# A change to a kernel

A Trainium2 kernel in raw Bass. Each change is traced through the code before it is run; then its result is given, and at the end why.

## The inputs

From the reference program:

~~~python
D_MODEL = 1024
BATCH = 1
SEQ = 512
DEPTH = 2
MEM_LEN = 256
BRANCH_WIDTH = D_MODEL // 2
N_BRANCH = 4
RWKV_HEAD_DIM = 64
RWKV_HEADS = BRANCH_WIDTH // RWKV_HEAD_DIM
RWKV_LORA = 64
RWKV_GN_EPS = 64e-5
MLA_NOPE = 64
MLA_ROPE = 32
MLA_V = 64
MLA_HEADS = BRANCH_WIDTH // MLA_V
MLA_Q_LORA = 3 * D_MODEL // 8
MLA_KV_LORA = D_MODEL // 4
ROPE_THETA = 10000.0
Q_BLOCK = 128
CONV_KERNEL = 31
XATTN_HEADS = 4
XATTN_HEAD_DIM = BRANCH_WIDTH // XATTN_HEADS
DEEPNORM_ALPHA = (2.0 * DEPTH) ** 0.25
DEEPNORM_BETA = (8.0 * DEPTH) ** -0.25
LN_EPS = 1e-5
RMS_EPS = 1e-6
MASK_VALUE = -1e30
RWKV_SHIFT_COLS = 3 * BRANCH_WIDTH + 2 * RWKV_LORA
SPLIT_SIZES = (
    RWKV_SHIFT_COLS, BRANCH_WIDTH,
    MLA_Q_LORA, MLA_KV_LORA, MLA_ROPE, BRANCH_WIDTH,
    2 * BRANCH_WIDTH, BRANCH_WIDTH,
    BRANCH_WIDTH, BRANCH_WIDTH,
    N_BRANCH * D_MODEL,
)
SPLIT_POINTS = tuple(int(s) for s in np.cumsum(SPLIT_SIZES)[:-1])
IN_COLS = int(sum(SPLIT_SIZES))
GRID_W = 64
def setup_inputs(seed=0):
    out = dict(first_inputs(seed))
    for name, value in second_inputs(seed + 1).items():
        if name != "x":
            out[name + "_2"] = value
    return out
def setup_inputs(seed=0):
    import zlib
    import numpy as np
    out = dict(_drawn_inputs(seed))
    spreads = {}
    factors = {'mem': 6.332,
     'b_gate': 8.0,
     'rwkv_w2': 8.0,
     'rwkv_a0': 8.0,
     'rwkv_a2': 2.762,
     'rwkv_k_k': 8.0,
     'rwkv_k_a': 8.0,
     'rwkv_lnx_g': 8.0,
     'rwkv_lnx_b': 8.0,
     'mla_q_norm': 8.0,
     'mla_w_uq': 5.014,
     'mla_kv_norm': 8.0,
     'mla_w_ukv': 3.745,
     'conv_b': 8.0,
     'conv_ln_g': 8.0,
     'conv_ln_b': 8.0,
     'xattn_w_mem_kv': 6.093,
     'ctx_2': 2.781,
     'b_ada_2': 2.886,
     'g_mix_2': 5.601,
     'g_ffn_2': 3.141,
     'q_gain_2': 8.0,
     'k_gain_2': 8.0,
     'pool_scale_2': 6.845}
    for name, (base, spread) in spreads.items():
        noise = np.random.default_rng([zlib.crc32(name.encode()), seed]).standard_normal(out[name].shape)
        drawn = base * np.exp(spread * noise) if base else spread * noise
        out[name] = __import__('jax').numpy.asarray(drawn.astype(out[name].dtype))
    for name, factor in factors.items():
        out[name] = (out[name] * factor).astype(out[name].dtype)
    return out
~~~

## The kernel

This version passes the check below. Parts that the changes do not touch are left out, as marked.

~~~python
from contextlib import ExitStack
import numpy as np
import concourse.bass as bass
from concourse import mybir
from concourse.alu_op_type import AluOpType as ALU
F32 = mybir.dt.float32
I32 = mybir.dt.int32
F32R = mybir.dt.float32r
ACT = mybir.ActivationFunctionType
AX_X = mybir.AxisListType.X
P = 128
T = 512
D = 1024
DK = D // P
W = 512
WT = W // P
NB = 4
LAYERS = 2
MEM = 256
CTX = 256
# ... lines 21 to 33 left out
for _name, _n in (("b_gate", 32), ("mu", 13), ("w0", 4), ("a0", 4), ("k_k", 4), ("k_a", 4), ("r_k", 4),
                  ("lnx_g", 4), ("lnx_b", 4), ("q_norm", 3), ("kv_norm", 2), ("conv_b", 4),
                  ("cln_g", 4), ("cln_b", 4), ("ln_g", 8), ("ln_b", 8), ("conv_w", WT * TAPS),
# ... lines 37 to 42 left out
for _name, _n in (("ident", 128), ("head_ones", 128), ("ones", 128), ("tri", 128), ("m0", 64),
                  ("lev", 6 * 64), ("eye", 64), ("causal", 128), ("swap", 32), ("freq", 1), ("sign", 1),
# ... lines 45 to 48 left out
STAGE_CHUNKS = (("rwkv", RW_TILES), ("mla", 6 + 3 + 2), ("conv", 8), ("xattn", 4 + 8), ("gates", 16),
                ("merge", 6 * 8), ("out", 8))
FIRST = {}
_at = 0
for _name, _n in STAGE_CHUNKS:
    FIRST[_name] = _at
# ... lines 55 to 61 stand in the diff
    def __call__(self, name):
        if name not in self.of:
            self.of[name] = self.handles[len(self.of)]
        return self.of[name]
class Stream:
    def __init__(self, W, source, is_split):
        self.ring, self.highs, self.lows, self.arrived, self.used, self.hi_made, self.lo_made = W
        self.source, self.splits = source, is_split
        self.sent = self.hi_at = self.lo_at = 0
    def send(self, sp, upto):
        for n in range(self.sent, upto):
            last = n - RING
            if last in self.splits:
                sp.wait_ge(self.lo_made, self.splits.index(last) + 1)
            elif last >= 0:
                sp.wait_ge(self.used, last + 1)
            sp.dma_start(self.ring[:, n % RING, :], self.source(n)).then_inc(self.arrived[n % RING], 16)
        self.sent = max(self.sent, upto)
    def hi(self, nc, act, upto):
        for n in range(self.hi_at, upto):
            if n in self.splits:
                s = self.splits.index(n)
                self.wait(act, n)
                if s >= PARTS:
                    act.wait_ge(self.used, self.splits[s - PARTS] + 1)
                nc.scalar.activation(self.high(n), self.chunk(n), ACT.Copy).then_inc(self.hi_made, 1)
        self.hi_at = max(self.hi_at, upto)
    def lo(self, nc, pool, upto):
        for n in range(self.lo_at, upto):
            if n in self.splits:
                pool.wait_ge(self.hi_made, self.splits.index(n) + 1)
                nc.gpsimd.tensor_tensor(self.low(n), self.chunk(n), self.high(n).bitcast(F32), ALU.subtract).then_inc(self.lo_made, 1)
        self.lo_at = max(self.lo_at, upto)
    def wait(self, eng, n):
        eng.wait_ge(self.arrived[n % RING], 16 * (n // RING + 1))
    def wait_high(self, pe, n):
        pe.wait_ge(self.hi_made, self.splits.index(n) + 1)
    def wait_split(self, pe, n):
        pe.wait_ge(self.lo_made, self.splits.index(n) + 1)
    def chunk(self, n):
        return self.ring[:, n % RING, :]
    def high(self, n):
        return self.highs[:, self.splits.index(n) % PARTS, :]
    def low(self, n):
        return self.lows[:, self.splits.index(n) % PARTS, :]
def with_high(nc, ps, high, xhigh, xlow, start, mark=None):
    mm = nc.tensor.matmul(ps, high, xhigh, start=start, stop=False)
    if mark is not None:
        mm.then_inc(mark, 1)
    nc.tensor.matmul(ps, high, xlow, start=False, stop=False)
def three(nc, ps, high, low, xhigh, xlow, start, stop, mark=None):
    mm = nc.tensor.matmul(ps, high, xhigh, start=start, stop=False)
    if mark is not None:
        mm.then_inc(mark, 1)
    nc.tensor.matmul(ps, high, xlow, start=False, stop=False)
    return nc.tensor.matmul(ps, low, xhigh, start=False, stop=stop)
def tile_of(chunk, k, m=P):
    return chunk[:, k * m:(k + 1) * m]
def build(nc, A):
    with ExitStack() as ctx:
        def sb(name, shape, dt=F32):
            return ctx.enter_context(nc.sbuf_tensor(name, shape, dt))
        pools = [[nc.alloc_semaphore(f"stage{p}_{i}") for i in range(50)] for p in range(2)]
        arrived = [nc.alloc_semaphore(f"chunk_arrived{i}") for i in range(RING)]
        used = nc.alloc_semaphore("chunks_used")
# ... lines 127 to 130 left out
        PS = ctx.enter_context(nc.psum_tensor("ps", [P, 8, 512], F32))
        turn = [0]
        def stage():
            turn[0] += 1
            return Names(pools[turn[0] % 2]), pools[(turn[0] + 1) % 2]
        WR = (sb("ring", [P, RING, CW]), sb("highs", [P, PARTS, CW], F32R), sb("lows", [P, PARTS, CW], F32R),
              arrived, used, hi_made, lo_made)
        mods = sb("mods", [P, LAYERS, 96])
        XH, XL = sb("x_high", [P, DK, T], F32R)[:, :, :], sb("x_low", [P, DK, T], F32R)[:, :, :]
        with ExitStack() as one:
            first(nc, one, A, PS, XH, XL, WR, mods, stage, loaded)
        with ExitStack() as two:
            second(nc, two, A, PS, XH, XL, WR, mods, stage, constants, stored)
def clear(sp, sems):
    for s in sems:
        sp.sem_clear(s)
class Pair:
    def __init__(self, query, key, value, nkeys, out, group, diagonal=None):
        self.query, self.key, self.value = query, key, value
        self.nkeys, self.out, self.group, self.diagonal = nkeys, out, group, diagonal
# ... lines 151 to 157 stand in the diff
    lead = 1 if wide else 2
    stats = small.rearrange("p (s u) -> p s u", s=4)
    first_batch, by_act, by_dve = [0], [0], [0]
    for p in pairs:
        first_batch.append(first_batch[-1] + len(p.batches))
# ... lines 163 to 165 left out
    for i, p in enumerate(pairs):
        half = len(p.batches) // 2
        copied += [("turned_act", by_act[i] + b + 1) for b in range(half)] + [("turned_dve", by_dve[i] + b + 1) for b in range(half)]
    ends = {p.group: i for i, p in enumerate(pairs)}
    def scores(i, u):
        n = pairs[i].nkeys
# ... lines 172 to 181 left out
    with nc.Block() as block:
# ... lines 183 to 186 left out
        def _(pe):
            def make_scores(i):
                p = pairs[i]
                if i >= lead:
                    pe.wait_ge(S("probs"), 2 * (i - lead + 1))
# ... lines 192 to 208 left out
            def product(i):
# ... lines 210 to 212 left out
                if p.group >= 2:
                    pe.wait_ge(S("out"), p.group - 1)
# ... lines 215 to 218 left out
                mm.then_inc(S("product"), 1)
# ... lines 220 to 231 left out
        def _(act):
            def exponent(i):
                for u in range(2):
# ... lines 235 to 238 left out
                    nc.scalar.activation(prob(i, u), scores(i, u), ACT.Exp, scale=scale, bias=stats[:, 1, n:n + 1], accum_out=stats[:, 2, n:n + 1]).then_inc(S("probs"), 1)
            def turned_out(i):
                p = pairs[i]
                if i >= 2:
                    act.wait_ge(S("product"), i - 1)
                for b in range(len(p.batches) // 2):
                    u, kb, n = p.batches[b]
                    act.wait_ge(S("turned"), first_batch[i] + b + 1)
                    nc.scalar.activation(turned_prob(i, u, kb, n), PS[:, bank(i, b), 0:n * P], ACT.Copy).then_inc(S("turned_act"), 1)
            def finish(g):
                act.wait_ge(S("product"), ends[g] + 1)
                dst, view = results[g]
                nc.scalar.activation(dst, view(PS[:, 6 + g % 2, :]), ACT.Copy).then_inc(S("out"), 1)
            exponent(0)
            for i in range(N + 2):
                if not wide and i + 1 < N:
                    exponent(i + 1)
                if 1 <= i <= N:
# ... lines 257 to 266 stand in the diff
                    n = 2 * i + u
                    nc.gpsimd.tensor_scalar(prob(i, u), prob(i, u), stats[:, 3, n:n + 1], None, ALU.mult).then_inc(S("normed"), 1)
        @block.vector
        def _(dve):
            v = nc.vector
            def maximum(i):
                p = pairs[i]
                dve.wait_ge(S("scores"), i + 1)
                if p.diagonal is not None:
                    for u in range(2):
                        s = scores(i, u)[:, p.diagonal:p.diagonal + P]
                        v.tensor_tensor(s, s, causal, ALU.add).then_inc(S("causal"), 1)
                for u in range(2):
                    n = 2 * i + u
                    if p.diagonal is not None:
                        dve.wait_ge(S("causal"), n + 1)
                    v.tensor_reduce(stats[:, 0, n:n + 1], scores(i, u), AX_X, ALU.max).then_inc(S("max"), 1)
                    dve.wait_ge(S("max"), n + 1)
                    v.tensor_scalar(stats[:, 1, n:n + 1], stats[:, 0, n:n + 1], -scale, None, ALU.mult).then_inc(S("negmax"), 1)
            def invert(i):
                dve.wait_ge(S("probs"), 2 * i + 2)
                v.reciprocal(stats[:, 3, 2 * i:2 * i + 2], stats[:, 2, 2 * i:2 * i + 2]).then_inc(S("inverse"), 1)
            def turned_out(i):
                p = pairs[i]
                half = len(p.batches) // 2
                if i >= 2:
                    dve.wait_ge(S("product"), i - 1)
                for b in range(half, 2 * half):
# ... lines 295 to 310 stand in the diff
    xh = XH.bitcast(F32)
    used = WR[4]
    cst = sb("cst", [P, NCST])
    par = sb("par", [P, NPAR])
    oneless = sb("oneless", [P, 4])
# ... lines 316 to 322 stand in the diff
    def par_col(name, k=0):
        a = PCOL[name] + k
        return par[:, a:a + 1]
    def XT(i, n=1, w=T):
        return X[:, i * T:(i + n) * T] if n == 1 else X[:, i * T:i * T + n * w].rearrange("p (n t) -> p n t", n=n)
    ident = C("ident", P)
    S, other = stage()
    with nc.Block() as block:
        @block.sync
        def _(sp):
            for k in range(0, DK, 2):
                sp.dma_start(X[:, (4 + k) * T:(6 + k) * T], A["xT"][:, k * T:(k + 2) * T]).then_inc(S(f"x_in{k}"), 16)
                if k == 0:
                    sp.dma_start(cst[:, :], A["cst1"]).then_inc(loaded, 16)
                    sp.dma_start(X[64:96, 0:T].bitcast(I32), A["pos"].partition_broadcast(32)).then_inc(loaded, 16)
# ... lines 338 to 373 left out
        def _(act):
            for k in range(DK):
                act.wait_ge(S(f"x_in{k // 2 * 2}"), 16)
                nc.scalar.activation(XH[:, k, :], XT(4 + k), ACT.Copy).then_inc(S("x_hi"), 1)
            act.wait_ge(S("angles"), 1)
            nc.scalar.activation(rope[64:96, 0, :], X[64:96, 3 * T:4 * T], ACT.Sin).then_inc(S("sines"), 1)
            nc.scalar.activation(rope[64:96, 1, :], X[64:96, T:2 * T], ACT.Sin).then_inc(S("sines"), 1)
        @block.gpsimd
        def _(pool):
            for k in range(DK):
                pool.wait_ge(S("x_hi"), k + 1)
                nc.gpsimd.tensor_tensor(XL[:, k, :], XT(4 + k), xh[:, k, :], ALU.subtract).then_inc(S("x_lo"), 1)
    with nc.Fori(0, LAYERS) as layer:
        stream = Stream(WR, lambda n: A["w1"][bass.ds(layer, 1), n, :, :].rearrange("l p c -> p (l c)"), SPLIT1)
        def gemm(pe, bank, n, rhs, done, m=P, base=0, wait_bank=None):
            stream.wait(pe, n)
            for k in range(DK):
                mm = nc.tensor.matmul(PS[base:base + m, bank, 0:rhs.shape[2]], tile_of(stream.chunk(n), k)[:, 0:m],
                                      rhs[:, k, :], start=(k == 0), stop=(k == DK - 1))
                if k == 0 and n:
                    mm.then_inc(used, 1)
            mm.then_inc(done, 1)
        def gemm3(pe, bank, n, xh, xl, done):
            stream.wait_high(pe, n)
            for k in range(DK):
                with_high(nc, PS[:, bank, :], tile_of(stream.high(n), k), xh[:, k, :], xl[:, k, :], k == 0, used if k == 0 and n else None)
            stream.wait_split(pe, n)
            for k in range(DK):
                mm = nc.tensor.matmul(PS[:, bank, :], tile_of(stream.low(n), k), xh[:, k, :], start=False, stop=(k == DK - 1))
            mm.then_inc(done, 1)
        n0 = FIRST["rwkv"]
# ... lines 405 to 414 left out
        S, other = stage()
# ... lines 416 to 637 left out
        S, other = stage()
# ... lines 639 to 856 left out
        n0 = FIRST["mla"]
        QL, QN = XT(4, 5), XT(9, 5)
        SQ, KP, RST = XT(14, 5), XT(19), XT(20, 2)
# ... lines 860 to 862 left out
        S, other = stage()
# ... lines 864 to 887 left out
                    mm = nc.tensor.matmul(PS[:, bank, :], C("ones", P), SQ[:, t, :], start=t in (0, 3), stop=t in (2, 4))
# ... lines 889 to 1023 left out
        n0, nx, ng = FIRST["conv"], FIRST["xattn"], FIRST["gates"]
        H0 = X[:, 0:4 * (T + TAPS - 1)].rearrange("p (c t) -> p c t", c=4)
        SGM, ACC, Y0, SQ, RST = XT(5, 4), XT(9, 4), XT(13, 4), XT(17, 4), XT(21)
        QX, KX, VX = XT(22, 4), X[:, 26 * T:28 * T].rearrange("p (h t) -> p h t", h=4), XT(28, 2)
        memT = XT(44, 8, MEM)
        GNOW, GLATER = XT(30, 4), XT(34, 8)
        S, other = stage()
        with nc.Block() as block:
# ... lines 1032 to 1071 left out
                    mm = nc.tensor.matmul(PS[:, 0, :], C("ones", P), ACC[:, c, :], start=(c == 0), stop=(c == 3))
# ... lines 1073 to 1075 left out
                    mm = nc.tensor.matmul(PS[:, 1, :], C("ones", P), SQ[:, c, :], start=(c == 0), stop=(c == 3))
                mm.then_inc(S("sumsq"), 1)
            @block.scalar
            def _(act):
                a = nc.scalar
                stream.hi(nc, act, n0 + 7)
                for c in range(4):
                    act.wait_ge(S("u"), 4 + c + 1)
                    a.activation(SGM[:, c, :], PS[:, 4 + c, :], ACT.Sigmoid).then_inc(S("gate"), 1)
                    stream.hi(nc, act, n0 + 8 + c)
                for t in range(10):
# ... lines 1087 to 1090 left out
                    act.wait_ge(S("product"), t + 1)
                    dst, src = ((QX[:, t, :], PS[:, 4 + t % 4, :]) if t < 4 else (KX[:, t - 4, :], PS[:, 4 + t % 4, 0:MEM]) if t < 8
                                else (VX[:, t - 8, :], PS[:, 4 + t - 8, :]))
                    a.activation(dst, src, ACT.Copy).then_inc(S("evicted"), 1)
                stream.hi(nc, act, ng + 2)
                for t in range(16):
                    act.wait_ge(S("gate_product"), t + 1)
                    if 4 <= t < 8:
                        act.wait_ge(S("gated"), t - 3)
                    a.activation(GNOW[:, t % 4, :] if t < 8 else GLATER[:, t - 8, :], PS[:, 4 + t % 4, :], ACT.Silu).then_inc(S("silu"), 1)
                    stream.hi(nc, act, ng + min(t + 3, 16 + 1))
                for c in range(4):
                    act.wait_ge(S("centred"), c + 1)
                    a.activation(SQ[:, c, :], Y0[:, c, :], ACT.Square).then_inc(S("sq"), 1)
                act.wait_ge(S("sumsq"), 1)
                a.activation(RST, PS[:, 1, :], ACT.Ln, scale=1.0 / W, bias=C("eps", 1, 2)).then_inc(S("log"), 1)
                act.wait_ge(S("log"), 1)
                a.activation(RST, RST, ACT.Exp, scale=-0.5).then_inc(S("rstd"), 1)
                for c in range(4):
                    act.wait_ge(S("normed"), c + 1)
                    a.activation(BR[:, 8 + c, :], Y0[:, c, :], ACT.Silu, scale=par_col("cln_g", c), bias=par_col("cln_b", c)).then_inc(S("branch"), 1)
            @block.vector
            def _(dve):
                v = nc.vector
                v.memset(H0[:, :, 0:TAPS - 1], 0.0).then_inc(S("pad"), 1)
                for c in range(4):
                    dve.wait_ge(S("gate"), c + 1)
# ... lines 1118 to 1120 left out
                for tap in range(TAPS):
                    for c in range(4):
# ... lines 1123 to 1126 left out
                        else:
                            dve.wait_ge(S("tap"), 4 * (tap - 1) + c + 1)
                            ins = v.scalar_tensor_tensor(out=ACC[:, c, :] if tap == TAPS - 1 else acc, in0=H0[:, c, tap:tap + T], scalar=w, in1=acc,
                                                         op0=ALU.mult, op1=ALU.add)
# ... lines 1131 to 1133 left out
                for c in range(4):
                    v.scalar_tensor_tensor(out=Y0[:, c, :], in0=PS[:, 0, :], scalar=-1.0 / W, in1=ACC[:, c, :], op0=ALU.mult, op1=ALU.add).then_inc(S("centred"), 1)
                dve.wait_ge(S("rstd"), 1)
                dve.wait_ge(S("centred"), 4)
                for c in range(4):
                    dve.wait_ge(S("sq"), c + 1)
                    v.tensor_tensor(Y0[:, c, :], Y0[:, c, :], RST, ALU.mult).then_inc(S("normed"), 1)
            @block.gpsimd
            def _(pool):
                stream.lo(nc, pool, ng + 2)
                for t in range(16):
                    if t < 8:
# ... lines 1146 to 1167 stand in the diff
            def _(sp):
                clear(sp, other)
                for c in range(2):
                    sp.dma_start(CB[:, c, :], A["cond"][c].partition_broadcast(P)).then_inc(S("cond"), 16)
                for t in range(48):
# ... lines 1173 to 1252 stand in the diff
            def _(sp):
                clear(sp, other)
                stream.send(sp, n0 + 8)
            @block.tensor
            def _(pe):
# ... lines 1258 to 1264 stand in the diff
                    pe.wait_ge(S("sq"), t + 1)
                    mm = nc.tensor.matmul(PS[:, 5, :], C("ones", P), SQ[:, t, :], start=(t == 0), stop=(t == 7))
                mm.then_inc(S("sumsq"), 1)
# ... lines 1268 to 1274 stand in the diff
                    a.activation(SQ[:, t, :], RR[:, t, :], ACT.Square).then_inc(S("sq"), 1)
                act.wait_ge(S("sumsq"), 1)
                a.activation(RST, PS[:, 5, :], ACT.Ln, scale=1.0 / D, bias=C("eps", 1, 2)).then_inc(S("log"), 1)
                act.wait_ge(S("log"), 1)
                a.activation(RST, RST, ACT.Exp, scale=-0.5).then_inc(S("rstd"), 1)
                for t in range(8):
                    act.wait_ge(S("normed"), t + 1)
# ... lines 1282 to 1293 stand in the diff
                    dve.wait_ge(S("residual_high"), t + 1)
                    v.scalar_tensor_tensor(out=RR[:, t, :], in0=XL[:, t, :].bitcast(F32), scalar=DEEP_ALPHA, in1=RR[:, t, :], op0=ALU.mult, op1=ALU.add).then_inc(S("residual"), 1)
                    if t:
                        dve.wait_ge(S("residual"), t + 1)
                        if t > 1:
                            dve.wait_ge(S("run"), t - 1)
                        v.tensor_tensor(RUN, RR[:, 0, :] if t == 1 else RUN, RR[:, t, :], ALU.add).then_inc(S("run"), 1)
                dve.wait_ge(S("sum"), 1)
                for t in range(8):
                    v.scalar_tensor_tensor(out=RR[:, t, :], in0=PS[:, 4, :], scalar=-1.0 / D, in1=RR[:, t, :], op0=ALU.mult, op1=ALU.add).then_inc(S("centred"), 1)
                dve.wait_ge(S("rstd"), 1)
                for t in range(8):
                    dve.wait_ge(S("sq"), t + 1)
                    v.tensor_tensor(RR[:, t, :], RR[:, t, :], RST, ALU.mult).then_inc(S("normed"), 1)
                def low(t):
                    if t % 2 or t == 6:
                        dve.wait_ge(S("x_high"), t + 1)
                        v.tensor_tensor(XL[:, t, :], SQ[:, t, :], xh[:, t, :], ALU.subtract).then_inc(S("x_low"), 1)
                for t in range(8):
                    dve.wait_ge(S("x_new"), t + 1)
                    v.tensor_copy(XH[:, t, :], SQ[:, t, :]).then_inc(S("x_high"), 1)
# ... lines 1315 to 1320 stand in the diff
            def _(sp):
                clear(sp, other)
                clear(sp, WR[3])
                clear(sp, WR[4:])
# ... lines 1325 to 1337 left out
for _name, _n in (("ident", 128), ("head_ones", 128), ("ones", 128), ("swap", 128), ("eps", 1), ("cos", T), ("sin", T), ("cs64", 256),
# ... lines 1339 to 1350 left out
def second(nc, ctx, A, PS, XH, XL, WR, mods, stage, constants, stored):
    def sb(name, shape, dt=F32):
        return ctx.enter_context(nc.sbuf_tensor(name, shape, dt))
# ... lines 1354 to 1360 left out
    def C(name, n=1, k=0):
        a = CCOL2[name] + k
        return cst[:, a:a + n]
    def par_col(name, k=0, n=1):
        a = PCOL2[name] + k
        return par[:, a:a + n]
    def tiles_of(X, i, n=1, w=T):
        a = X[:, i * T:i * T + n * w]
        return a if n == 1 else a.rearrange("p (n t) -> p n t", n=n)
    ident = C("ident", P)
# ... lines 1371 to 1373 left out
    for layer in range(LAYERS):
        update = layer < LAYERS - 1
        stream = Stream(WR, lambda n: A["w2"][layer, n, :, :], list(range(NCHUNK2)))
        used = WR[4]
        room = ExitStack()
        mixed = room.enter_context(nc.sbuf_tensor(f"mixed{layer}", [P, 12 * T], F32))
        lower = ExitStack()
        Y = lower.enter_context(nc.sbuf_tensor(f"tiles{layer}", [P, 32 * T], F32))
        above = ExitStack()
        HC, HCL = (above.enter_context(nc.sbuf_tensor(f"context_{part}{layer}", [P, DK, CTX], F32R))[:, :, :] for part in ("high", "low"))
        def XT(i, n=1, w=T):
            return tiles_of(Y, i, n, w)
# ... lines 1386 to 1389 left out
        def gemm(pe, n, outs, ready=None):
            stream.wait_high(pe, n)
            for i, (ps, high, low, done) in enumerate(outs):
                for k in range(DK):
                    if ready is not None:
                        ready(pe, full[i], k)
                    with_high(nc, ps, tile_of(stream.high(n), k), high[:, k, :], low[:, k, :], k == 0, mark(n, i == 0 and k == 0))
            stream.wait_split(pe, n)
            for i, (ps, high, low, done) in enumerate(outs):
                for k in range(DK):
                    mm = nc.tensor.matmul(ps, tile_of(stream.low(n), k), high[:, k, :], start=False, stop=(k == DK - 1))
                mm.then_inc(done, 1)
# ... lines 1402 to 1420 left out
                    nc.tensor.matmul(PS[:, 3, 0:1], C("ones", P), C("ones"), start=True, stop=True).then_inc(used, 1)
# ... lines 1422 to 1424 left out
                        nc.tensor.matmul(PS[:, s["bank"], 0:n], C("ones", P), stats[nm][:, :], start=True, stop=True).then_inc(self.S("summed" + nm), 1)
# ... lines 1426 to 1428 left out
                            nc.tensor.matmul(PS[:, s["bank"], 0:n], C("ones", P), self.slots[nm][:, t % (4 if nm == "x" else 8), :], start=(t == 0), stop=(t == DK - 1)).then_inc(self.S("summed" + nm), 1)
# ... lines 1430 to 1509 left out
                            mm = three(nc, PS[:, s["bank"] + banks[j], 0:s["n"]], tile_of(stream.high(n + j), k), tile_of(stream.low(n + j), k),
                                       s["h"][:, k, :], s["l"][:, k, :], k == 0, k == DK - 1, mark)
# ... lines 1512 to 1515 left out
        n0 = FIRST2["in"]
# ... lines 1517 to 1536 left out
        S, other = stage()
        norm = Norm(S, 0, SH1, streams, Y[:, 18 * T:28 * T], layer > 0)
        with nc.Block() as block:
# ... lines 1540 to 1606 left out
            def _(dve):
                v = nc.vector
                def rotate(i):
                    dst = items[i][3]
# ... lines 1611 to 1633 left out
            def _(act):
# ... lines 1635 to 1647 left out
                for j, t in enumerate(tiles):
                    for s in streams:
# ... lines 1650 to 1653 left out
                        dst = where[s["name"]][t[0]]
# ... lines 1655 to 1657 left out
                        else:
                            dst = dst[:, t[1], :]
# ... lines 1660 to 1674 left out
        S, other = stage()
        with nc.Block() as block:
# ... lines 1677 to 1682 left out
            def _(pool):
# ... lines 1684 to 1689 left out
                for s in full:
# ... lines 1691 to 1695 left out
                    for c in range(2):
# ... lines 1697 to 1699 left out
                        lo, hi = s2[0:64, 8:8 + n], s4[64:128, 8:8 + n]
                        if c:
                            link(g.tensor_tensor(s8[:, 4:w - 4], s4[:, 2:w - 6], s4[:, 6:w - 2], ALU.add))
                            link(g.tensor_tensor(s2[64:128, 8:8 + n], s8[64:128, 4:4 + n], s8[64:128, 12:12 + n], ALU.add))
                            lo, hi = s8[0:64, 8:8 + n], s2[64:128, 8:8 + n]
# ... lines 1705 to 1764 left out
        pairs = [self_pair(p, q) for p in range(4) for q in range(T // P)]
        results = [(MX[:, p, :], lambda bank: bank) for p in range(4)]
# ... lines 1767 to 1771 left out
        def project(first, kt, rhs, gate, split=(), squares=None):
# ... lines 1773 to 1776 left out
            with nc.Block() as block:
# ... lines 1778 to 1782 left out
                def _(pe):
                    for m in range(8):
# ... lines 1785 to 1790 left out
                        for n, ks in segments.items():
                            if (m * kt + ks[0]) % 8 == 0:
                                stream.wait_split(pe, n)
                            for i, s in enumerate(full):
                                high, low = rhs[s["name"]]
# ... lines 1796 to 1799 left out
                                    mm = three(nc, PS[:, s["bank"] + m % 4, 0:s["n"]], tile_of(stream.high(n), b), tile_of(stream.low(n), b),
                                               high[:, k, :], low[:, k, :], k == 0, k == kt - 1, mark(n, i == 0 and b == 0))
# ... lines 1802 to 1835 left out
                        nc.vector.tensor_tensor(low, x, high.bitcast(F32), ALU.subtract).then_inc(S("low" + nm), 1)
# ... lines 1837 to 1849 left out
        with nc.sbuf_tensor(f"mixed_parts{layer}", [P, 24 * T], F32R) as parts:
            MH, ML, MHc, MLc = tiles_of(parts, 0, 8), tiles_of(parts, 8, 8), tiles_of(parts, 16, 8, CTX), tiles_of(parts, 20, 8, CTX)
# ... lines 1852 to 1854 left out
            with nc.sbuf_tensor(f"output_squares{layer}", [P, 3 * T], F32) as sq:
                project(FIRST2["out"], 8, {"x": (MH, ML), "c": (MHc, MLc)}, GA1, split, {"x": tiles_of(sq, 0, 2), "c": tiles_of(sq, 2, 2, CTX)})
        room.close()
        HC, HCL = (room.enter_context(nc.sbuf_tensor(f"context_again_{part}{layer}", [P, DK, CTX], F32R))[:, :, :] for part in ("high", "low"))
# ... lines 1859 to 1865 left out
        for part in range(2):
# ... lines 1867 to 1869 left out
            with nc.Block() as block:
# ... lines 1871 to 1888 left out
                def _(act):
                    def high(t):
                        for s in full:
                            act.wait_ge(S("act" + s["name"]), t + 1)
                            nc.scalar.activation(FFN[s["name"]][0][:, t, :], PR[s["name"]][:, t % 2, :], ACT.Copy).then_inc(S("high" + s["name"]), 1)
# ... lines 1894 to 1908 left out
                def _(pool):
                    def low(t):
                        for s in full:
                            pool.wait_ge(S("high" + s["name"]), t + 1)
                            nc.gpsimd.tensor_tensor(FFN[s["name"]][1][:, t, :], PR[s["name"]][:, t % 2, :], FFN[s["name"]][0][:, t, :].bitcast(F32), ALU.subtract).then_inc(S("low" + s["name"]), 1)
# ... lines 1914 to 1920 left out
                def _(dve):
                    if norm is not None:
                        norm.vector(dve)
                    for t in range(FH):
                        for s in full:
                            dve.wait_ge(S("silu" + s["name"]), t + 1)
                            dve.wait_ge(S("up" + s["name"]), t + 1)
                            if t >= 2:
                                dve.wait_ge(S("low" + s["name"]), t - 1)
# ... lines 1930 to 1932 left out
        S, other = stage()
# ... lines 1934 to 1939 left out
    S, other = stage()
# ... lines 1941 to 1958 left out
def chunks1(I, l):
# ... lines 1960 to 1970 left out
    for a in (0, 3, 6):
        out.append(fill(np.concatenate(heads[a:a + 3], 1)))
    ukv = I["mla_w_ukv"][l].reshape(256, 8, 128)
    out.append(np.concatenate([blocks(ukv[:, h, :64]) for h in range(8)], 1))
# ... lines 1975 to 1978 left out
    out += [blocks(mk[:, t * P:(t + 1) * P]) for t in range(4)]
    out += [blocks(mk[k * 256:(k + 1) * 256, 512:]) for k in range(4)]
    for name in ("rw_g", "mla_g", "conv_g", "xg"):
        out += [cols(name, t) for t in range(4)]
    ob = I["w_o_branch"][l]
# ... lines 1984 to 1990 stand in the diff
    return v.reshape(-1, P).T
def params1(I, l):
    out = np.zeros((P, NPAR), np.float32)
    def put(name, a):
        out[:, PCOL[name]:PCOL[name] + a.shape[1]] = a
    put("b_gate", colsof(I["b_gate"][l].reshape(-1)))
# ... lines 1997 to 2001 left out
    put("conv_w", I["conv_w"][l].reshape(TAPS, WT, P).transpose(2, 1, 0).reshape(P, WT * TAPS))
    put("w2a2", np.concatenate([I["rwkv_w2"][l], I["rwkv_a2"][l]], 0))
    return out
def consts1():
# ... lines 2006 to 2019 left out
    for lv in range(6):
        n = 1 << lv
        t, s = half[:, None], half[None, :]
        low = (t // (2 * n) == s // (2 * n)) & ((t // n) % 2 == 1) & ((s // n) % 2 == 0)
# ... lines 2024 to 2062 left out
    for part in range(2):
# ... lines 2064 to 2089 left out
def counts(n):
    t = np.arange(n)
    out = np.zeros((P, 2, n), np.float32)
    for g, w in enumerate((2, 4, 8, 16)):
        lo, hi = np.clip(t - w // 2, 0, n), np.clip(t + w - w // 2, 0, n)
# ... lines 2095 to 2150 left out
~~~

## The check

Each version is built for the chip and then run in the instruction-level simulator with its race detector on. The run must end, and the outputs must be finite and agree with the reference within bounds. A version can fail by a data race, a semaphore race, a deadlock, NaN or inf, wrong values, a read of memory that it has not written, or a refusal by the build. The simulator fills memory that was never written with NaN and refuses most reads of bytes that still belong to an earlier tile.

## Change 1, to the kernel above

~~~diff
--- before.py
+++ after.py
@@ -55,7 +55,7 @@
     _at += _n
 NCHUNK1 = _at
 SPLIT1 = [FIRST[_name] + _i for _name, _n in (("rwkv", RW_TILES), ("mla", 6), ("conv", 8), ("xattn", 4), ("gates", 16)) for _i in range(_n)]
-SPLIT1 += [FIRST["merge"] + _i for _i in range(48) if _i % 3]
+SPLIT1 += [FIRST["merge"] + _i for _i in range(48 + 8)]
 class Names:
     def __init__(self, handles):
         self.handles, self.of = handles, {}
@@ -151,7 +151,7 @@
         self.blocks = nkeys // P
         per = 3 if self.blocks > 4 else 4
         self.batches = [(u, k, min(per, self.blocks - k)) for u in range(2) for k in range(0, self.blocks, per)]
-def attention(nc, stage, PS, ident, causal, pairs, results, scale, probs, probsT, small):
+def attention(nc, stage, PS, ident, causal, pairs, results, scale, probs, probsT, small, gates=None, opening=None):
     S, other = stage()
     N = len(pairs)
     wide = max(p.nkeys for p in pairs) > 512
@@ -257,10 +257,12 @@
                     turned_out(i - 1)
                 if wide and i + 1 < N:
                     exponent(i + 1)
-                if i >= 2 and ends[pairs[i - 2].group] == i - 2:
+                if gates is None and i >= 2 and ends[pairs[i - 2].group] == i - 2:
                     finish(pairs[i - 2].group)
         @block.gpsimd
         def _(pool):
+            if opening is not None:
+                opening(S)
             for i in range(N):
                 pool.wait_ge(S("inverse"), i + 1)
                 for u in range(2):
@@ -295,16 +297,22 @@
                     u, kb, n = p.batches[b]
                     dve.wait_ge(S("turned"), first_batch[i] + b + 1)
                     v.tensor_copy(turned_prob(i, u, kb, n), PS[:, bank(i, b), 0:n * P]).then_inc(S("turned_dve"), 1)
+            def finish(g):
+                dve.wait_ge(S("product"), ends[g] + 1)
+                dst, view = results[g]
+                v.tensor_tensor(dst, view(PS[:, 6 + g % 2, :]), gates[g], ALU.mult).then_inc(S("out"), 1)
             maximum(0)
-            for i in range(N + 1):
+            for i in range(N + 2):
                 if not wide and i + 1 < N:
                     maximum(i + 1)
                 if i < N:
                     invert(i)
                 if wide and i + 1 < N:
                     maximum(i + 1)
-                if i >= 1:
+                if 1 <= i <= N:
                     turned_out(i - 1)
+                if gates is not None and i >= 2 and ends[pairs[i - 2].group] == i - 2:
+                    finish(pairs[i - 2].group)
 def first(nc, ctx, A, PS, XH, XL, WR, mods, stage, loaded):
     def sb(name, shape, dt=F32):
         return ctx.enter_context(nc.sbuf_tensor(name, shape, dt))
@@ -316,7 +324,8 @@
     chunk_decays = sb("chunk_decays", [P, 4 * NCH])
     rope = sb("rope", [P, 2, T])
     BR = sb("BR", [P, NB * WT, T])
-    X = sb("X", [P, 48 * T])
+    room = ExitStack()
+    X = room.enter_context(nc.sbuf_tensor("X", [P, 48 * T], F32))
     def C(name, n=1, k=0):
         a = CCOL[name] + k
         return cst[:, a:a + n]
@@ -1146,22 +1155,31 @@
                         pool.wait_ge(S("silu"), t + 1)
                         nc.gpsimd.tensor_tensor(BR[:, t, :], BR[:, t, :], GNOW[:, t % 4, :], ALU.mult).then_inc(S("gated"), 1)
                     stream.lo(nc, pool, ng + min(t + 3, 16 + 1))
+        def gate_conv(S):
+            for c in range(4):
+                nc.gpsimd.tensor_tensor(BR[:, 8 + c, :], BR[:, 8 + c, :], GLATER[:, c, :], ALU.mult).then_inc(S("conv_gated"), 1)
         def memory_pair(p, q):
             return Pair(lambda u: QX[:, 2 * p + u, q * P:(q + 1) * P], lambda u: KX[:, 2 * p + u, :],
                         lambda u, kb: VX[:, kb, (2 * p + u) * P:(2 * p + u + 1) * P], MEM,
                         lambda u, bank: bank[:, (2 * u + q % 2) * P:(2 * u + q % 2 + 1) * P], 2 * p + q // 2)
         attention(nc, stage, PS, ident, None, [memory_pair(p, q) for p in range(2) for q in range(4)],
                   [(BR[:, 12 + 2 * (g // 2):14 + 2 * (g // 2), 256 * (g % 2):256 * (g % 2) + 256], lambda bank: bank.rearrange("p (u t) -> p u t", u=2)) for g in range(4)],
-                  128.0 ** -0.5, [XT(0), XT(1), XT(2)], [XT(4), XT(5)], XT(14))
+                  128.0 ** -0.5, [XT(0), XT(1), XT(2)], [XT(4), XT(5)], XT(14),
+                  [GLATER[:, 4 + 2 * (g // 2):6 + 2 * (g // 2), 256 * (g % 2):256 * (g % 2) + 256] for g in range(4)], gate_conv)
+        room.close()
         n0 = FIRST["merge"]
-        MG = XT(12, 8)
+        room = ExitStack()
+        BL, BH = (room.enter_context(nc.sbuf_tensor(f"branches_{part}", [P, NB * WT, T], F32R))[:, :, :] for part in ("low", "high"))
+        Y = room.enter_context(nc.sbuf_tensor("merging", [P, 16 * T], F32))
+        def YT(i, n=1):
+            return Y[:, i * T:(i + n) * T] if n == 1 else Y[:, i * T:(i + n) * T].rearrange("p (n t) -> p n t", n=n)
+        GATE, WEIGHTED, MG = YT(0, 4), YT(4, 4), BR[:, 0:8, :]
+        AD = WEIGHTED[:, 0, 0:96].rearrange("p (m c) -> p m c", c=2)
+        PROD, CB = Y[:, 8 * T:10 * T], Y[:, 10 * T:14 * T].rearrange("p (c k) -> p c k", c=2)
         def gate_chunk(i):
-            return n0 + 6 * (i // 4) + 3 * (i % 4 // 2) + 1 + i % 2
-        AD = X[:, 4 * T:4 * T + 96].rearrange("p (m c) -> p m c", c=2)
-        CB = X[:, 30 * T:34 * T].rearrange("p (c k) -> p c k", c=2)
-        PROD = X[:, 28 * T:30 * T]
+            return n0 + 6 * (i // 4) + 3 * (i % 4 // 2) + i % 2
         def rows_of(t):
-            return X[:, (20 + 2 * (t % 4)) * T:(22 + 2 * (t % 4)) * T]
+            return BR[:, 8 + 2 * (t % 4):10 + 2 * (t % 4), :].rearrange("p a t -> p (a t)")
         S, other = stage()
         with nc.Block() as block:
             @block.sync
@@ -1173,80 +1191,90 @@
                     stream.send(sp, n0 + t + RING)
                     if t >= 4:
                         sp.wait_ge(S("ada"), 2 * (t - 3))
+                    elif t == 0:
+                        sp.wait_ge(S("branch_low"), 16)
                     sp.dma_start(rows_of(t), A["ada"][bass.ds(layer, 1), t, :, :].rearrange("l p c -> p (l c)")).then_inc(S(f"rows{t % 4}"), 16)
             @block.tensor
             def _(pe):
                 for m in range(8):
-                    for n in range(4):
-                        i = 4 * m + n
-                        o = n0 + 6 * m + 3 * (n // 2)
-                        if i >= 4:
-                            pe.wait_ge(S("weighted"), i - 3)
-                        if n % 2 == 0:
-                            stream.wait(pe, o)
-                        bank = 4 + i % 4
-                        if n % 2 == 0:
-                            for nn in (n, n + 1):
-                                if 4 * m + nn >= 4:
-                                    pe.wait_ge(S("weighted"), 4 * m + nn - 3)
-                                if m == 0 and nn >= 2:
-                                    pe.wait_ge(S("gated"), 4 * (nn - 1))
-                                for k in range(4):
-                                    mm = nc.tensor.matmul(PS[:, 4 + (4 * m + nn) % 4, :], stream.chunk(o)[:, (nn % 2) * 512 + k * P:(nn % 2) * 512 + (k + 1) * P],
-                                                          BR[:, 4 * nn + k, :], start=(k == 0), stop=(k == 3))
-                                    if nn == n and k == 0:
-                                        mm.then_inc(used, 1)
-                                mm.then_inc(S("product"), 1)
-                        if i >= 4:
-                            pe.wait_ge(S("gate"), i - 3)
-                        gemm3(pe, i % 4, gate_chunk(i), XH, XL, S("gate_product"))
+                    for n in (0, 2):
+                        for i in (4 * m + n, 4 * m + n + 1):
+                            if i >= 4:
+                                pe.wait_ge(S("gate"), i - 3)
+                            gemm3(pe, i % 4, gate_chunk(i), XH, XL, S("gate_product"))
+                        o = n0 + 6 * m + 3 * (n // 2) + 2
+                        stream.wait_high(pe, o)
+                        for nn in (n, n + 1):
+                            if m:
+                                pe.wait_ge(S("weighted"), 4 * m + nn - 3)
+                            for k in range(4):
+                                if m == 0:
+                                    pe.wait_ge(S("branch_low"), 4 * nn + k + 1)
+                                with_high(nc, PS[:, 4 + nn, :], tile_of(stream.high(o), 4 * (nn % 2) + k), BH[:, 4 * nn + k, :], BL[:, 4 * nn + k, :],
+                                          k == 0, used if nn == n and k == 0 else None)
+                        stream.wait_split(pe, o)
+                        for nn in (n, n + 1):
+                            for k in range(4):
+                                mm = nc.tensor.matmul(PS[:, 4 + nn, :], tile_of(stream.low(o), 4 * (nn % 2) + k), BH[:, 4 * nn + k, :], start=False, stop=(k == 3))
+                            mm.then_inc(S("product"), 1)
             @block.scalar
             def _(act):
+                def branch_high(b):
+                    nc.scalar.activation(BH[:, b, :], BR[:, b, :], ACT.Copy).then_inc(S("branch_high"), 1)
                 stream.hi(nc, act, gate_chunk(1) + 1)
+                for b in range(8):
+                    branch_high(b)
                 act.wait_ge(S("cond"), 32)
                 nc.scalar.activation(CB, CB, ACT.Silu).then_inc(S("silu_c"), 1)
+                stream.hi(nc, act, gate_chunk(1) + 2)
                 for i in range(32):
                     act.wait_ge(S("gate_product"), i + 1)
                     if i >= 4:
                         act.wait_ge(S("weighted"), i - 3)
-                    nc.scalar.activation(XT(i % 4), PS[:, i % 4, :], ACT.Sigmoid, bias=par_col("b_gate", 8 * (i % 4) + i // 4)).then_inc(S("gate"), 1)
-                    stream.hi(nc, act, min(gate_chunk(i + 2) + 1, n0 + 48))
+                    nc.scalar.activation(GATE[:, i % 4, :], PS[:, i % 4, :], ACT.Sigmoid, bias=par_col("b_gate", 8 * (i % 4) + i // 4)).then_inc(S("gate"), 1)
+                    if i < 2:
+                        for b in range(8 + 4 * i, 12 + 4 * i):
+                            branch_high(b)
+                    stream.hi(nc, act, min(gate_chunk(i + 2) + (1 if i % 2 else 2), n0 + 48 + 1))
             @block.vector
             def _(dve):
                 v = nc.vector
+                for b in range(16):
+                    dve.wait_ge(S("branch_high"), b + 1)
+                    v.tensor_tensor(BL[:, b, :], BR[:, b, :], BH[:, b, :].bitcast(F32), ALU.subtract).then_inc(S("branch_low"), 1)
                 for i in range(32):
                     m, n = i // 4, i % 4
                     dve.wait_ge(S("gate"), i + 1)
                     dve.wait_ge(S("product"), i + 1)
-                    dst = MG[:, m, :] if n == 0 else XT(8 + i % 4)
+                    dst = MG[:, m, :] if n == 0 else WEIGHTED[:, n, :]
                     if i >= 4 and n:
                         dve.wait_ge(S("merged"), 3 * m - 3 + n)
-                    v.tensor_tensor(dst, PS[:, 4 + i % 4, :], XT(i % 4), ALU.mult).then_inc(S("weighted"), 1)
+                    v.tensor_tensor(dst, PS[:, 4 + i % 4, :], GATE[:, i % 4, :], ALU.mult).then_inc(S("weighted"), 1)
                     if n:
                         dve.wait_ge(S("weighted"), i + 1)
                         if n > 1:
                             dve.wait_ge(S("merged"), 3 * m + n - 1)
-                        v.tensor_tensor(MG[:, m, :], MG[:, m, :], XT(8 + i % 4), ALU.add).then_inc(S("merged"), 1)
-                    if i == 0:
+                        v.tensor_tensor(MG[:, m, :], MG[:, m, :], WEIGHTED[:, n, :], ALU.add).then_inc(S("merged"), 1)
+                    if i == 2:
                         dve.wait_ge(S("silu_c"), 1)
-                    for t in range(min(48, 48 * i // 28), min(48, 48 * (i + 1) // 28)):
+                    for t in range(max(0, 48 * (i - 2) // 28), min(48, 48 * (i - 1) // 28)):
                         dve.wait_ge(S(f"rows{t % 4}"), 16 * (t // 4 + 1))
                         for c in range(2):
                             if 2 * t + c:
                                 dve.wait_ge(S("ada"), 2 * t + c)
                             v.tensor_tensor_reduce(PROD, rows_of(t), CB[:, c, :], 1.0, 0.0, ALU.mult, ALU.add, AD[:, t, c:c + 1]).then_inc(S("ada"), 1)
                 dve.wait_ge(S("ada"), 96)
-                v.tensor_copy(mods[:, bass.ds(layer, 1), :].rearrange("p l m -> p (l m)"), X[:, 4 * T:4 * T + 96]).then_inc(S("mods"), 1)
+                v.tensor_copy(mods[:, bass.ds(layer, 1), :].rearrange("p l m -> p (l m)"), WEIGHTED[:, 0, 0:96]).then_inc(S("mods"), 1)
             @block.gpsimd
             def _(pool):
-                stream.lo(nc, pool, gate_chunk(1) + 1)
-                for t in range(8):
-                    nc.gpsimd.tensor_tensor(BR[:, 8 + t, :], BR[:, 8 + t, :], GLATER[:, t, :], ALU.mult).then_inc(S("gated"), 1)
-                    if t == 3:
-                        stream.lo(nc, pool, gate_chunk(2) + 1)
-                stream.lo(nc, pool, n0 + 48)
+                stream.lo(nc, pool, n0 + 48 + 1)
+        room.close()
         n0 = FIRST["out"]
-        RR, SQ, RST, RUN = XT(0, 8), XT(8, 8), XT(16), XT(21)
+        room = ExitStack()
+        MH, ML = (room.enter_context(nc.sbuf_tensor(f"merged_{part}", [P, DK, T], F32R))[:, :, :] for part in ("high", "low"))
+        RR, SQ = (room.enter_context(nc.sbuf_tensor(name, [P, DK, T], F32))[:, :, :] for name in ("residuals", "residual_squares"))
+        Y = room.enter_context(nc.sbuf_tensor("merged", [P, 16 * T], F32))
+        RST, RUN = YT(0), YT(1)
         S, other = stage()
         with nc.Block() as block:
             @block.sync
@@ -1258,7 +1286,17 @@
                 for t in range(8):
                     if t >= 4:
                         pe.wait_ge(S("residual"), t - 3)
-                    gemm(pe, t % 4, n0 + t, MG, S("product"))
+                    if t == 0:
+                        stream.wait_high(pe, n0)
+                        for k in range(DK):
+                            pe.wait_ge(S("merged_low"), k + 1)
+                            with_high(nc, PS[:, 0, :], tile_of(stream.high(n0), k), MH[:, k, :], ML[:, k, :], k == 0, used if k == 0 else None)
+                        stream.wait_split(pe, n0)
+                        for k in range(DK):
+                            mm = nc.tensor.matmul(PS[:, 0, :], tile_of(stream.low(n0), k), MH[:, k, :], start=False, stop=(k == DK - 1))
+                        mm.then_inc(S("product"), 1)
+                    else:
+                        gemm3(pe, t % 4, n0 + t, MH, ML, S("product"))
                 pe.wait_ge(S("run"), 7)
                 nc.tensor.matmul(PS[:, 4, :], C("ones", P), RUN, start=True, stop=True).then_inc(S("sum"), 1)
                 for t in range(8):
@@ -1268,7 +1306,13 @@
             @block.scalar
             def _(act):
                 a = nc.scalar
-                a.activation(XT(22)[:, 0:1], C("ones"), ACT.Ln).then_inc(S("table"), 1)
+                for k in range(DK):
+                    a.activation(MH[:, k, :], MG[:, k, :], ACT.Copy).then_inc(S("merged_high"), 1)
+                    if k == 1:
+                        stream.hi(nc, act, n0 + 2)
+                for t in range(3, 9):
+                    stream.hi(nc, act, n0 + t)
+                a.activation(YT(2)[:, 0:1], C("ones"), ACT.Ln).then_inc(S("table"), 1)
                 act.wait_ge(S("table"), 1)
                 for t in range(8):
                     act.wait_ge(S("centred"), t + 1)
@@ -1282,12 +1326,16 @@
                     a.activation(SQ[:, t, :], RR[:, t, :], ACT.Identity, scale=par_col("ln_g", t), bias=par_col("ln_b", t)).then_inc(S("x_new"), 1)
             @block.gpsimd
             def _(pool):
+                stream.lo(nc, pool, n0 + 8)
                 for t in range(0, 6, 2):
                     pool.wait_ge(S("x_high"), t + 1)
                     nc.gpsimd.tensor_tensor(XL[:, t, :], SQ[:, t, :], xh[:, t, :], ALU.subtract).then_inc(S("x_low_pool"), 1)
             @block.vector
             def _(dve):
                 v = nc.vector
+                for k in range(DK):
+                    dve.wait_ge(S("merged_high"), k + 1)
+                    v.tensor_tensor(ML[:, k, :], MG[:, k, :], MH[:, k, :].bitcast(F32), ALU.subtract).then_inc(S("merged_low"), 1)
                 for t in range(8):
                     dve.wait_ge(S("product"), t + 1)
                     v.scalar_tensor_tensor(out=RR[:, t, :], in0=xh[:, t, :], scalar=DEEP_ALPHA, in1=PS[:, t % 4, :], op0=ALU.mult, op1=ALU.add).then_inc(S("residual_high"), 1)
@@ -1315,6 +1363,7 @@
                     if t:
                         low(t - 1)
                 low(7)
+        room.close()
         S, other = stage()
         with nc.Block() as block:
             @block.sync
@@ -1984,7 +2033,7 @@
     for m in range(8):
         o = [blocks(ob[n][:, m * P:(m + 1) * P]) for n in range(4)]
         g = [cols("merge", 8 * n + m) for n in range(4)]
-        out += [np.concatenate(o[0:2], 1), g[0], g[1], np.concatenate(o[2:4], 1), g[2], g[3]]
+        out += [g[0], g[1], np.concatenate(o[0:2], 1), g[2], g[3], np.concatenate(o[2:4], 1)]
     out += [blocks(I["w_out"][l][:, m * P:(m + 1) * P]) for m in range(8)]
     return np.stack(out)
 def colsof(v):
~~~

### Trace

1. The diff, hunk by hunk.
- `SPLIT1` now holds all 48 merge chunks and the 8 out chunks. This touches `hi_made`, `lo_made` and the slots of `highs` and `lows`.
- `attention` gains `gates` and `opening`. With gates, `finish` moves from ACT to DVE (PSUM banks 6 and 7, `S("out")`), and the DVE loop grows to `N + 2`.
- `X` gets its own `room`, closed after the memory attention.
- `gate_conv` runs on Pool in the attention block: `BR` 8..11 times `GLATER` 0..3.
- Merge: new `BL`, `BH`, `Y`; `gate_chunk` renumbered; `rows_of` moves into `BR` 8..15; SP waits `branch_low` 16 at t = 0; PE, ACT, DVE and Pool rewritten.
- Out: `MH`, `ML`, `RR`, `SQ`, `Y` allocated; `gemm3` used; high and low parts made by ACT, DVE and Pool.
- `chunks1` emits g0, g1, o01, g2, g3, o23.

2. Does `finish` on DVE close a cycle? Groups end at pairs 1, 3, 5, 7, so finish(0) runs at i = 3, after `maximum(4)`, `invert(3)` and `turned_out(2)`. ACT earlier ran it after `exponent(4)` and `turned_out(2)`, and `exponent(4)` itself follows `maximum(4)`. Group 2's product waits `out` >= 1, and finish(0) needs only `product` >= 2. At i = 9, finish(3) waits `product` 8. The shapes are [P,2,256] for destination, PSUM view and gate, with only one PSUM input. The group test `pe.wait_ge(S("out"), p.group - 1)` protects each bank. This closes.

3. Are the gates intact? `GLATER` is tiles 34..41 of X. The attention scratch is tiles 0, 1, 2, 4, 5 and from 14, and the operands are 22..29. `gate_conv` touches `BR` 8..11 and finish touches `BR` 12..15, so they are disjoint. The next reads are in a later block.

4. Space of the new rooms. X is 48T. Merge takes 16T + 16T + 16T = 48T, and out takes 8T + 8T + 8T + 8T + 16T = 48T. Growth is zero. Inside `Y`, GATE is 0..3, WEIGHTED 4..7, PROD 8..9 and CB 10..13. `AD` is in WEIGHTED tile 0, which no n uses because n == 0 goes to `MG`.

5. Chunk order. `gate_chunk` gives 0, 1, 3, 4, 6, 7 for i = 0..5, and o is 2, 5, 8. PE consumes 0, 1, 2, 3, 4, 5, matching `chunks1`. `used` rises once per chunk. In conv, `ng + min(t + 3, 16 + 1)` now also makes the parts of chunk n0, at t = 14. It needs that chunk to have arrived in conv; that send is left out, so nothing is concluded from it.

6. Merge, SP. At t = 0, `stream.send(sp, n0 + t + RING)` sends up to chunk n0 + RING - 1. Then `sp.wait_ge(S("branch_low"), 16)` stands before any later send. Chunk n0 + RING goes out only at t = 1. Could conv have sent it already? Conv's sends are unchanged. In the passing version chunk n0 was unsplit, so sending n0 + RING needed `used` >= n0 + 1, which only merge's PE could give. Conv therefore did not send it.

7. What does `branch_low` 16 need? DVE's sixteenth subtraction waits `branch_high` 16. ACT makes 0..7 before the loop, 8..11 at i = 0 and 12..15 at i = 1.
ACT in order: hi up to chunk 1; branches 0..7; silu of `CB`; `stream.hi(..., gate_chunk(1) + 2)`, chunk 2; then i = 0: gate_product 1, sigmoid, branches 8..11, and `stream.hi(nc, act, min(gate_chunk(i + 2) + (1 if i % 2 else 2), n0 + 48 + 1))`. At i = 0 that is gate_chunk(2) + 2 = n0 + 5, so chunks n0+3 and n0+4. `hi` calls `self.wait(act, n)` on `arrived` for n0+4, ahead of branches 12..15 on the same in-order ACT stream.

8. Has n0+4 been sent? Only if RING >= 5. RING's line is left out, so its bound comes from space. In bytes per partition, live together before X closes:
- X 98304, BR 32768, x_high and x_low 32768: 163840.
- rope 4096: 167936.
- cst, named columns 128*4 + 64 + 384 + 64 + 128 + 32 + 1 + 1 = 1186, plus at least 3 for `eps`: 4756. Sum 172692.
- par, 32 + 13 + 20 + 8 + 3 + 2 + 4 + 8 + 16 + 124 + 512 = 742 columns: 2968. Sum 175660.
- mods 768, oneless 16: 176444, without `chunk_decays` and unseen tensors.
The Trainium skill's SBUF page leaves about 208 KiB after the descriptor scratch, 212992 bytes. The remainder is 36548.
A chunk is 8 blocks of 128 fp32 columns, 4096 bytes, and the stream takes RING + 2 * PARTS of them. Nine need 36864, which exceeds 36548, so at most eight fit.
PARTS = 1 cannot work: `hi` of a chunk would wait `used` for that chunk's own first matmul, which waits for that `hi`. So PARTS >= 2 and RING <= 4.

9. The state with RING = 4, PARTS = 2. Chunks n0..n0+3 have arrived. ACT makes n0+3 once `used` reaches n0 + 2, which PE gives since `branch_low` 1 is available. ACT then waits for n0+4 to arrive. `branch_high` is 12 and `branch_low` reaches 12 at most. SP waits for 16. DVE waits `branch_high` 13. PE can finish o01 and i = 2, then lacks chunk n0+4. Pool waits its `hi_made`. Nobody advances. A smaller RING stops no later. The only escape is RING >= 5, which needs more SBUF than step 8 leaves.

10. Remaining merge places. Row ranges: i = 0, 1 are empty, i = 2 gives t = 0, i = 29 gives 46 and 47, so all 48 are covered. Rows overwrite `BR` 8..15 only after `branch_low` 16, and DVE's subtractions follow ACT's copies, so there is no race. `MG` m in 0..7 is written by DVE after it has waited `product`, which PE gives only behind its waits on `branch_low` for DVE's reads of these tiles of BR, with `branch_high` already waited. PE's `weighted` wait 4m + nn - 3 frees bank 4 + nn: for m = 1, nn = 0 it is 1, which is right. The last hi at i = 30 covers chunks 47 and 48; SP's rows 47 need lo of chunk 46, made at i = 28.

11. Out block. `merged_low` k + 1 gates PE's k-th high product. hi of chunks 1..7 waits only on `used`, and PE's `residual` waits are served by DVE without ACT. The pair MH and ML is written before it is read.

12. Weighing. No race, stale read or arithmetic fault appears in the printed lines. The cycle of steps 6 to 9 is independent of schedule: SP holds chunk n0+4 behind `branch_low` 16, and ACT holds branches 12..15 behind the arrival of chunk n0+4. It rests on RING <= 4, supported by the byte sum and not by a printed constant. The forecast is a hang in the merge block of the first layer.

Verdict before the run: it deadlocks (chance of passing: 14 in 100).

### Result

The version deadlocked.

~~~text
DeadlockException: Deadlock detected!
simulate(): machine quiescent with 56 timeline(s) still parked — deadlock:
  core 0 I-24507: parked on SemWait { wait: SyncWait { sync_type: semaphore, id: 101, ant_name: Some("stage0_1"), wait_mode: sem_ge_imm, wait_value: Some(16), wait_reg: None }, receive_overhead_ns: 0 }
  core 0 I-7629: parked on SemWait { wait: SyncWait { sync_type: semaphore, id: 204, ant_name: Some("high_made"), wait_mode: sem_ge_imm, wait_value: Some(51), wait_reg: None }, receive_overhead_ns: 29 }
~~~

## Trying a fix

Steps 6 to 9 found it. `stage0_1`, waited to 16, is `branch_low`, the second name SP takes in merge. `high_made` 51 is likely chunk n0+3, with 13 `rwkv` tiles, so RING is likely 3. A repair must make `branch_high` 12..15 before `stream.hi` waits for unsent chunks.

~~~diff
--- before.py
+++ after.py
@@ -1223,5 +1223,5 @@
                     nc.scalar.activation(BH[:, b, :], BR[:, b, :], ACT.Copy).then_inc(S("branch_high"), 1)
                 stream.hi(nc, act, gate_chunk(1) + 1)
-                for b in range(8):
+                for b in range(16):
                     branch_high(b)
                 act.wait_ge(S("cond"), 32)
@@ -1233,7 +1233,4 @@
                         act.wait_ge(S("weighted"), i - 3)
                     nc.scalar.activation(GATE[:, i % 4, :], PS[:, i % 4, :], ACT.Sigmoid, bias=par_col("b_gate", 8 * (i % 4) + i // 4)).then_inc(S("gate"), 1)
-                    if i < 2:
-                        for b in range(8 + 4 * i, 12 + 4 * i):
-                            branch_high(b)
                     stream.hi(nc, act, min(gate_chunk(i + 2) + (1 if i % 2 else 2), n0 + 48 + 1))
             @block.vector
~~~

ACT now makes all sixteen copies after chunks n0 and n0+1, before needing chunk n0+2. DVE's subtractions need only those copies, so SP passes 16 and resumes sending. Counts and space are unchanged. With RING 3, the row products stay ahead: item 2 needs one row and has one; item 4 needs four and has five. What remains is a fault that the hang hid in the later merge, the out block or left-out lines. Chance of passing: 83 in 100.

The patched version passed the check.

The pass confirms that the sixteen early copies open the cycle; it was not run on a chip. It is a cure: SP's wait on `branch_low` stays. It gives up making copies 8..15 behind the first gates. "A repair must make" is too strong: by the code, SP could instead send the chunks before its wait. RING 3 and 13 tiles were guesses at left-out lines, which the pass does not prove.

## Why change 1 failed

The code's rule decides: each queue meets its waits in program order, so a wait also holds back everything behind it. Before the change, SP's first four row loads went into X with no wait between them beyond those inside `send`, and ACT had no branch copies to make behind a look-ahead. A chip would hang too.

The trace in hindsight. The forecast was right. Steps 6 and 7 decided it: SP holds later sends behind `branch_low` 16, while ACT asks for an unsent chunk before branches 12..15.

Step 9 is likely off by one chunk. "Chunks n0..n0+3 have arrived", said for RING = 4, likely does not hold in this run. "PE can finish o01 and i = 2" then fails too, because i = 2 uses `gate_chunk(2)` = n0+3. Step 12's "behind the arrival of chunk n0+4" is likely n0+3. Step 9's "A smaller RING stops no later" had covered this. Step 11's "waits only on `used`" leaves out that `hi` also waits for the chunk's arrival, the very wait that closed the cycle in merge.

Step 8's sums recount correctly (36548 left against 36864), though it bounds RING only at 4. Step 6 on conv's sends rested on left-out lines. The hang bears out the doubt cast on RING >= 5, and the patched version's pass fits the same cycle.

To carry over. When a load queue gets a new wait on work by another engine, check that the engine can finish that work using only chunks sent before the wait, counting every look-ahead that stands in front of it.
